# A change to a kernel

A Trainium2 kernel in Tile for eight cores. Each change is traced through the code before it is run; then its result is given, and at the end why.

## The inputs

From the reference program:

~~~python
D_MODEL = 1024
BATCH = 1
SEQ = 256
DEPTH = 2
DEC_BATCH = 1
DEC_SEQ = 1024
PAST_LEN = 256
GRID_W = 64
D_HYENA = 256
D_SCONV = 256
N_HEADS = 8
QK_NOPE = 64
QK_ROPE = 32
QK_DIM = QK_NOPE + QK_ROPE
V_DIM = 64
D_MLA = N_HEADS * V_DIM
D_MIX = D_HYENA + D_SCONV + D_MLA
Q_LORA = 256
KV_LORA = 128
ROPE_THETA = 10000.0
HY_EMB = 33
HY_BANDS = (HY_EMB - 1) // 2
HY_FF = 64
HY_FAST_DECAY = 0.3
HY_SLOW_DECAY = 1.5
HY_TARGET = 1e-2
HY_SHIFT = 0.05
D_FF = ((8 * D_MODEL) // 3 + 255) // 256 * 256
N_IN = 3 * D_HYENA + 3 * D_SCONV + Q_LORA + KV_LORA + QK_ROPE
EPS = 1e-6
Q_BLOCK = 128
kernel_name = 'hybrid_hyena_sconv_mla_diffusion_step'
~~~

The reference program's inputs, by name, type and shape, before any split over the cores:

~~~text
x_prompt: bfloat16 [1, 256, 1024]
x_sample: bfloat16 [1, 1024, 1024]
cache_ckv: bfloat16 [1, 2, 256, 128]
cache_kpe: bfloat16 [1, 2, 256, 32]
c: bfloat16 [1, 1024]
c_ctx: bfloat16 [1024]
w_mod: bfloat16 [2, 1024, 6144]
b_mod: bfloat16 [2, 6144]
g_norm1: bfloat16 [2, 1024]
w_in: bfloat16 [2, 1024, 1952]
hy_conv: bfloat16 [2, 3, 768]
hy_w1: bfloat16 [2, 33, 64]
hy_b1: bfloat16 [2, 64]
hy_freq: bfloat16 [2, 64]
hy_w2: bfloat16 [2, 64, 64]
hy_b2: bfloat16 [2, 64]
hy_w3: bfloat16 [2, 64, 512]
hy_bias: bfloat16 [2, 256]
sc_conv: bfloat16 [2, 3, 256]
g_q: bfloat16 [2, 256]
w_uq: bfloat16 [2, 256, 768]
g_kv: bfloat16 [2, 128]
w_ukv: bfloat16 [2, 128, 1024]
g_qh: bfloat16 [2, 96]
g_kh: bfloat16 [2, 96]
g_grp: bfloat16 [2, 1024]
w_out: bfloat16 [2, 1024, 1024]
g_norm2: bfloat16 [2, 1024]
w_ff_gate: bfloat16 [2, 1024, 2816]
w_ff_up: bfloat16 [2, 1024, 2816]
w_ff_down: bfloat16 [2, 2816, 1024]
~~~

## The kernel

This version passes the check below. Parts that the changes do not touch are left out, as marked.

~~~python
import math
import numpy as np
import ml_dtypes
import concourse.bass as bass
from concourse import mybir
F32 = mybir.dt.float32
BF = mybir.dt.bfloat16
HF = mybir.dt.float16
AF = mybir.ActivationFunctionType
ALU = mybir.AluOpType
AX = mybir.AxisListType
RG = [list(range(8))]
EPS = 1e-6
T = 160
# ... lines 15 to 63 left out
def kernel(tc, ins, outs):
    nc = tc.nc
    V, S, G, PE, SY = nc.vector, nc.scalar, nc.gpsimd, nc.tensor, nc.sync
# ... lines 67 to 83 left out
    wn0, wp0 = wn.copy(), wp.copy()
# ... lines 85 to 94 left out
    with ExitStack() as es:
# ... lines 96 to 109 left out
        def bc(ap, shape):
            return ap.broadcast_to(shape)
# ... lines 112 to 117 left out
        def bulk(out, in_, depth=3, gate=None):
# ... lines 119 to 123 left out
            CHAIN.append(i)
# ... lines 125 to 129 left out
        G.dma_start(out=ident[:], in_=d_id[:, :])
# ... lines 131 to 134 left out
        def load_wm(l):
            ws = []
            for hh in range(2):
                w = fp.tile([128, 8, 384], BF, tag="wmod", name="wmod", bufs=2)
                bulk(w[:], ins["w_mod"][l][:, hh * 384:(hh + 1) * 384].rearrange("(k p) n -> p k n", p=128))
                ws.append(w)
# ... lines 141 to 179 left out
        sgn = cp.tile([128, 1], F32, name="sgn")
        def load_win(l):
            wl = wi.tile([128, 8, 416], BF, tag="winl", name="winl", bufs=1)
            w = wi.tile([128, 8, 1536], BF, tag="win", name="win", bufs=1)
            src = ins["w_in"][l].rearrange("(k p) n -> p k n", p=128)
            def D(o, i):
                SY.dma_start(out=o, in_=i)
            D(wl[:], src[:, :, 1536:1952])
            for a in range(0, 1536, 384):
                D(w[:, :, a:a + 384], src[:, :, a:a + 384])
# ... lines 190 to 193 left out
        G.dma_start(out=vrow[32:44, :], in_=rows(ins["b_mod"][:, :]))
        G.dma_start(out=vrow[0:16, :], in_=rows(ins["g_norm1"][:, :]))
        G.dma_start(out=vrow[16:32, :], in_=rows(ins["g_norm2"][:, :]))
        G.dma_start(out=vrow[44:48, :], in_=rows(ins["g_q"][:, :]))
        G.dma_start(out=vrow[48:50, :], in_=ins["g_kv"][:, :])
        WM0 = load_wm(0)
        SY.dma_start(out=xin[:], in_=ins["x_sample"][0])
        SY.dma_start(out=xinp[:], in_=ins["x_prompt"][0])
        SY.dma_start(out=sgn[:], in_=d_sgn[:, :])
# ... lines 203 to 208 left out
        for l in range(2):
            uq = cp.tile([128, 2, 96], BF, name=f"uq{l}")
            SY.dma_start(out=uq[:], in_=ins["w_uq"][l].rearrange("(k p) n -> p k n", p=128))
            uqs.append(uq)
            w = cp.tile([128, 128], BF, name=f"ukv{l}")
            SY.dma_start(out=w[:], in_=ins["w_ukv"][l])
            wukv.append(w)
# ... lines 216 to 222 left out
        ET = mybir.EngineType
        hand0 = tc.manual_schedule(engines={ET.PE, ET.DVE, ET.Activation})
# ... lines 225 to 230 left out
        ors = cp.tile([128, 2], F32, name="ors")
        G.memset(ors[:], 1.0)
        orr = cp.tile([128, 2], F32, name="orr")
        ones = {}
        for n in (1024, 512, 256, 128):
            ones[n] = cp.tile([128, 128], BF, name=f"ones{n}")
            G.memset(ones[n][:], 1.0 / n)
        epst = {}
        for n in (1, 96, 128, 512):
            epst[n] = cp.tile([128, 1], F32, name=f"eps{n}")
            G.memset(epst[n][:], EPS * n)
        def table_log_exp():
            tc.keep_in_program_order(S.preload_act_table_set("natural_log_exp_and_others"))
        def rstd_of(out, in_, n=1):
            S.activation(out, in_, AF.Ln, bias=epst[n][0:out.shape[0], :])
            S.activation(out, out, AF.Exp, scale=-0.5)
        lat = pp.tile([128, LAT], HF, name="lat")
        G.memset(lat[:, 480:640], 0.0)
        gath = pp.tile([128, 10, LAT], HF, name="gath")
        G.memset(gath[:, 0, 672:704], 0.0)
        G.memset(gath[:, 9, 672:704], 0.0)
        zsend = pp.tile([128, 8, 64], HF, name="zsend")
        zrecv = pp.tile([128, 8, 64], HF, name="zrecv")
# ... lines 254 to 256 left out
        orecv = pp.tile([128, 8, 128], HF, name="orecv")
        KT = pp.tile([97, 1536], HF, name="KT")
        QT = pp.tile([97, 1280], HF, name="QT")
        VA = pp.tile([128, 12, 65], HF, name="VA")
        cT = cp.tile([128, 8, 2], HF, name="cT")
        vec = cp.tile([128, 114], F32, name="vec")
        def cond_rows():
# ... lines 264 to 274 stand in the diff
        mods, Ab = [None, None], [None, None]
        MODP = {}
        def mod_own(l, wm):
            pm = ACC()
            for m in range(6):
                for k in range(8):
                    PE.matmul(pm[:, 2 * m:2 * m + 2], wm[m // 3][:, k, (m % 3) * 128:(m % 3 + 1) * 128], cT[:, k, :], start=(k == 0), stop=(k == 7))
                yield
            MODP[l] = V.tensor_tensor(out=modp[:, l, :].rearrange("p (m g) -> p m g", g=2), in0=pm[:, 0:12].rearrange("p (m g) -> p m g", g=2),
                            in1=bc(vec[:, 102 + 6 * l:108 + 6 * l].unsqueeze(2), [128, 6, 2]), op=ALU.add)
        def mod_gather(l):
            with tc.collective(replica_groups=RG, shared_outs=[modg[:, l]], sems=1) as cc:
                (rv,) = cc.sems
                inc = cc.remote_dma_broadcast_einops(modg[:, l], modp[:, l], remote_sem=rv, repeat="R p f -> S p R f")
                cc.wait_inc(rv, inc, acquire=[modg[:, l]])
            def put():
                mod_put(l)
            return put
        def mod_put(l):
# ... lines 294 to 296 left out
            for i, (si, gi) in enumerate(((1, 0), (4, 16))):
                V.scalar_tensor_tensor(out=ab[:, i], in0=md[:, si], scalar=1.0,
                                       in1=bc(vec[:, gi + 8 * l:gi + 8 * l + 8].unsqueeze(2), [128, 8, 2]), op0=ALU.add, op1=ALU.mult)
# ... lines 300 to 304 left out
        def norm_ms(sq):
# ... lines 306 to 309 left out
            rstd_of(rstd[:], ms[:, 0:T])
            return rstd
        def warm(n):
            p = P()
            for _ in range(n):
                PE.matmul(p[:, 0:128], ones[1024][:], ones[1024][:], start=True, stop=True)
        kfs = []
        def filt_mlp():
            w2f = fp.tile([128, 128], BF, name="w2f")
            prf = fp.tile([128, 3], F32, name="prf")
            G.memset(w2f[:], 0.0)
# ... lines 321 to 325 left out
        def filt_stage(st):
# ... lines 327 to 334 left out
            for a, b in ch:
                p = P()
                PE.matmul(p[:, 0:b - a], lw[:], cur[:, a:b], start=True, stop=True)
                V.tensor_scalar(u[:, a:b], p[:, 0:b - a], prf[:, st:st + 1], prf[:, 2:3], ALU.add, ALU.mult)
            yield
            for a, b in ch:
                V.tensor_scalar(n1[:, a:b], u[:, a:b], MAGIC, -MAGIC, ALU.add, ALU.add)
            for a, b in ch:
                V.tensor_tensor(out=u[:, a:b], in0=u[:, a:b], in1=n1[:, a:b], op=ALU.subtract)
            yield
            for a, b in ch:
                S.activation(hn[:, a:b], u[:, a:b], AF.Sin, scale=2 * math.pi * (1.0 - 1e-6))
        def filt_taps(l):
            hw = fp.tile([128, 10, 2, 32], F32, tag="hw", name="hw")
            q = slice(64 * l, 64 * l + 64)
            for a, n in ((0, 8), (8, 2)):
                p = P()
                for k in range(n):
                    PE.matmul(p[:, k * 64:(k + 1) * 64], FL["h"][q, (a + k) * 128:(a + k + 1) * 128], FL["w3b"][q].rearrange("k h c -> k (h c)"), start=True, stop=True)
                V.tensor_tensor(out=hw[:, a:a + n], in0=p[:, 0:n * 64].rearrange("p (k h c) -> p k h c", k=n, h=2), in1=FL["win"][:, a:a + n], op=ALU.mult)
            pm2 = fp.tile([128, 10, 2, 64], HF, tag="pm2", name="pm2", bufs=2)
            V.tensor_tensor(out=pm2[:, :, 0, 0:32], in0=hw[:, :, 0], in1=hw[:, :, 1], op=ALU.add)
            V.tensor_tensor(out=pm2[:, :, 0, 32:64], in0=hw[:, :, 0], in1=hw[:, :, 1], op=ALU.subtract)
            V.tensor_scalar(pm2[:, :, 1], pm2[:, :, 0], sgn[:], None, ALU.mult)
            return pm2
        def filt_dft(l, pm2):
            kr = cp.tile([128, 5, 2, 32], HF, name=f"kr{l}")
            ki = cp.tile([128, 5, 2, 2, 32], HF, name=f"ki{l}")
            for a, nj, f0, nf, mat in ((0, 8, 0, 4, cs), (8, 2, 4, 1, csp)):
                tmps = []
                for i in range(2):
                    p = P()
                    for f in range(nf):
                        for k in range(nj):
                            PE.matmul(p[:, f * 128:(f + 1) * 128], mat[:, i, k, f * 128:(f + 1) * 128], pm2[:, a + k].rearrange("p b c -> p (b c)"), start=(k == 0), stop=(k == nj - 1))
                        yield
                    t_ = fp.tile([128, 512], F32, tag="kt", name="kt", bufs=2)[:].rearrange("p (f c) -> p f c", f=4)
                    V.tensor_tensor(out=t_[:, 0:nf], in0=p[:, 0:nf * 128].rearrange("p (f c) -> p f c", c=128), in1=FL["rot"][:, f0:f0 + nf, i], op=ALU.mult)
                    tmps.append(t_)
                kk = fp.tile([128, 4, 2, 2, 32], F32, tag="kk", name="kk")
                V.tensor_tensor(out=kk[:, 0:nf].rearrange("p f b h c -> p f (b h c)"), in0=tmps[0][:, 0:nf], in1=tmps[1][:, 0:nf], op=ALU.add)
                for b in range(2):
                    V.scalar_tensor_tensor(out=kr[:, f0:f0 + nf, b], in0=bc(FL["bia"][:, l].unsqueeze(1), [128, nf, 32]), scalar=1.0 / (nf * 256), in1=kk[:, 0:nf, b, 0], op0=ALU.mult, op1=ALU.add)
# ... lines 378 to 403 stand in the diff
        SY.dma_start(out=vrow2[16:52, :], in_=ins["hy_conv"][:, :, :].rearrange("l t (a b) -> (l t a) b", b=128))
        SY.dma_start(out=vrow2[52:64, :], in_=ins["sc_conv"][:, :, :].rearrange("l t (a b) -> (l t a) b", b=128))
        for a in range(0, 1536, 384):
            after(SY.dma_start(out=w0[:, :, a:a + 384], in_=win_src0[:, :, a:a + 384]), tiny)
        ckp = cp.tile([128, 4, 32], BF, name="ckp")
        SY.dma_start(out=ckp[:], in_=ins["cache_kpe"][0].rearrange("l (t p) c -> p (l t) c", p=128))
        ck = fp.tile([128, 4, 128], BF, name="ck")
# ... lines 411 to 415 left out
        warm(40)
        def norm_h(rstd, a, b, early=None):
            h = wk.tile([128, 8, T], HF, tag="h", name="h", bufs=1)
            xn = wk.tile([128, 8, T], HF, tag="xn", name="xn", bufs=1)
            def xmul(q):
                k2 = slice(2 * q, 2 * q + 2)
                V.tensor_tensor(out=xn[:, k2, 0:128], in0=x[:, k2, 0:128], in1=bc(rstd[:, 0:128].unsqueeze(1), [128, 2, 128]), op=ALU.mult)
            V.tensor_tensor(out=xn[:, :, 128:160], in0=x[:, :, 128:160], in1=bc(rstd[:, 128:160].unsqueeze(1), [128, 8, 32]), op=ALU.mult)
# ... lines 424 to 428 left out
            V.tensor_tensor(out=xn[:, :, 128:160], in0=xn[:, :, 128:160], in1=bc(a[:, :, 1:2], [128, 8, 32]), op=ALU.mult)
            V.tensor_tensor(out=h[:, :, 128:160], in0=xn[:, :, 128:160], in1=bc(b[:, :, 1:2], [128, 8, 32]), op=ALU.add)
            for q in range(4):
# ... lines 432 to 434 left out
                V.tensor_scalar(h[:, k, 0:128], xn[:, k, 0:128], a[:, k, 0:1], b[:, k, 0:1], ALU.mult, ALU.add)
                k = 2 * q + 1
                S.activation(h[:, k, 0:128], xn[:, k, 0:128], AF.Identity, scale=a[:, k, 0:1], bias=b[:, k, 0:1])
            return h
        def front_mm(l):
# ... lines 440 to 452 left out
            qv = [p[:, 0:384].rearrange("p (t c) -> p t c", t=4) for p in qb]
            AK = wk.tile([128, 768], F32, tag="mix", name="AK")[:].rearrange("p (t c) -> p t c", t=8)
            jk = wk.tile([128, 3, T], BF, tag="sql", name="jk")[:].rearrange("p a b -> p (a b)")[:, 0:384].rearrange("p (t c) -> p t c", t=4)
            rk = wk.tile([128, 8], F32, tag="qr1", name="rk")
            rq = wk.tile([128, 8], F32, tag="qr0", name="rq")
            for b in range(2):
                S.activation(AK[:, 4 * b:4 * b + 4], kv[b], AF.Square)
                V.tensor_reduce(rk[:, 4 * b:4 * b + 4], AK[:, 4 * b:4 * b + 4], AX.X, ALU.add)
            rstd_of(rk[:], rk[:], 96)
            return kv, qv, vb, AK, jk, rk, rq
        def project_in(l, rstd, WIN):
            wl, W = WIN
            if l == 0:
                h = norm_h(rstd, None, None, early=mod_put0)
            else:
                h = norm_h(rstd, Ab[l][:, 0], mods[l][:, 0])
            hbv = lat[:, 672:704].rearrange("p (k c) -> p k c", c=4)
            V.tensor_copy(hbv[:, :, 0:2], h[:, :, 0:128:127])
            V.tensor_copy(hbv[:, :, 2:4], h[:, :, 128:160:31])
            pl = P()
            pk = P()
            for i in range(3):
                for k in range(8):
# ... lines 476 to 483 stand in the diff
            for i in range(2):
                PE.matmul(msl[:, 0:T], ones[256][:], sql[:, i], start=(i == 0), stop=(i == 1))
            PE.matmul(msl[:, T:2 * T], ones[128][:], sql[:, 2], start=True, stop=True)
            S.copy(lat[0:32, 480:640], pk[0:32, 0:T])
# ... lines 488 to 497 stand in the diff
                                       in1=rl[:, 0 if i < 2 else 1], op0=ALU.mult, op1=ALU.mult)
            with tc.collective(replica_groups=RG, shared_outs=[gath[:]], sems=1) as cc:
                (rv,) = cc.sems
                inc = cc.remote_dma_broadcast_einops(gath[:, 1:9, :], lat[:], remote_sem=rv, repeat="R p f -> S p R f")
                cc.wait_inc(rv, inc, acquire=[gath[:]])
            ub = wk.tile([128, 12, 164], HF, tag="ub", name="ub")
            for g3 in range(4):
                if l == 0 and g3 == 1:
                    gains()
                    cl = context_latents()
                    next(cl)
                    pm2s.append(filt_taps(0))
                if l == 0 and g3 == 2:
                    next(cl)
# ... lines 512 to 531 left out
                def evac(g3=g3, pvw=pvw):
                    S.copy(ub[:, 3 * g3:3 * g3 + 3, 1:129], pvw[:, :, 0:128])
# ... lines 534 to 548 left out
        G.memset(zsend[:], 0.0)
        G.memset(ysend[:], 0.0)
        G.memset(osend[:], 0.0)
        G.memset(KT[96:97, :], 1.0)
        G.memset(VA[:, :, 64:65], 1.0)
        gqk, M1, M2 = [], [], []
        def gains():
            for l in range(2):
                gf = cp.tile([128, 2, 96], F32, name=f"gqk{l}")
# ... lines 558 to 561 left out
                gqk.append(gf)
            V.tensor_scalar(gkv[:], vec[:, 100:102], 128 ** 0.5, None, ALU.mult)
        def rope_tables():
            for l in range(2):
                gf = gqk[l]
                m1 = cp.tile([128, 2, 8, 32], F32, name=f"m1_{l}")
                m2 = cp.tile([128, 2, 8, 32], F32, name=f"m2_{l}")
                for j in (1, 0):
                    G.tensor_tensor(out=m1[:, j], in0=rope[:, :, 0], in1=bc(gf[:, j, 64:96].unsqueeze(1), [128, 8, 32]), op=ALU.mult)
                    for h in range(2):
                        for a in range(2):
                            o = a * 16 + h * 8
                            oo = a * 16 + (1 - h) * 8
                            G.tensor_tensor(out=m2[:, j, :, o:o + 8], in0=rope[:, :, 1, o:o + 8],
                                            in1=bc(gf[:, j, 64 + oo:72 + oo].unsqueeze(1), [128, 8, 8]), op=ALU.mult)
                M1.append(m1)
                M2.append(m2)
        gkv = cp.tile([128, 2], F32, name="gkv")
        cxT = cp.tile([128, 4, 128], HF, name="cxT")
        def context_latents():
            sqc = fp.tile([128, 1280], F32, tag="fu", name="sqc")[:, 0:512].rearrange("p (t c) -> p t c", t=4)
            S.activation(sqc, ck[:], AF.Square)
            rsc = fp.tile([128, 4], F32, name="rsc")
            V.tensor_reduce(rsc[:], sqc, AX.X, ALU.add)
            rstd_of(rsc[:], rsc[:], 128)
            cn = fp.tile([128, 4, 128], HF, name="cn")
            V.tensor_tensor(out=cn[:], in0=ck[:], in1=bc(rsc[:].unsqueeze(2), [128, 4, 128]), op=ALU.mult)
            yield
# ... lines 590 to 592 left out
            for l in range(2):
                S.activation(cxT[:, 2 * l:2 * l + 2], ptc[:, l * 256:(l + 1) * 256].rearrange("p (t c) -> p t c", t=2), AF.Copy, scale=gkv[:, l:l + 1])
            yield
        def plain_norm(src, n, l, js, name):
# ... lines 597 to 599 left out
            S.activation(a[:, 0:n], src, AF.Square)
            V.tensor_reduce(r[:, 0:n], a[:, 0:n], AX.X, ALU.add)
            rstd_of(r[:, 0:n], r[:, 0:n], 96)
            V.tensor_tensor(out=a[:, 0:n], in0=src, in1=bc(r[:, 0:n].unsqueeze(2), [128, n, 96]), op=ALU.mult)
            for i, j in enumerate(js):
                V.tensor_tensor(out=o[:, 2 * i:2 * i + 2], in0=a[:, 2 * i:2 * i + 2], in1=bc(gqk[l][:, j].unsqueeze(1), [128, 2, 96]), op=ALU.mult)
            return o
        def context_keys(l):
# ... lines 608 to 613 left out
            S.copy(VA[:, 10:12, 0:64], pm[:, 192:320].rearrange("p (t c) -> p t c", t=2))
            def put():
                pt = PH()
                for i in range(2):
                    PE.transpose(pt[0:96, i * 128:(i + 1) * 128], o[:, i, :], ident16[:])
                S.copy(KT[0:96, 1280:1536], pt[0:96, 0:256])
# ... lines 620 to 625 left out
        def conv(dst, src, base, tile_i, stride, E=None):
# ... lines 627 to 630 left out
            E.tensor_scalar(dst, src[:, 0:162], wv(0), None, ALU.mult)
            E.scalar_tensor_tensor(out=dst, in0=src[:, 1:163], scalar=wv(1), in1=dst, op0=ALU.mult, op1=ALU.add)
            E.scalar_tensor_tensor(out=dst, in0=src[:, 2:164], scalar=wv(2), in1=dst, op0=ALU.mult, op1=ALU.add)
        def front(l, open_wa, banks, ub, edges):
            puts = [edges(0)]
            kv, qv, vb, AK, jk, rk, rq, evac = banks
            AQ = wk.tile([128, 2, T], F32, tag="rl", name="AQ")[:].rearrange("p a b -> p (a b)")[:, 0:256].rearrange("p (t c) -> p t c", t=8)
            OK = wk.tile([128, 8, T], HF, tag="ymix", name="OK")[:].rearrange("p a b -> p (a b)")[:, 0:768].rearrange("p (t c) -> p t c", t=8)
            OQ = wk.tile([128, 8, T], HF, tag="xn", name="OQ", bufs=1)[:].rearrange("p a b -> p (a b)")[:, 0:768].rearrange("p (t c) -> p t c", t=8)
            cv = wk.tile([128, 6, 162], HF, tag="cv", name="cv")
            gt = wk.tile([128, 2, 162], HF, tag="scv", name="gt")
            zz = wk.tile([128, 2, 162], HF, tag="zz", name="zz")
            for t_ in range(4):
                S.activation(jk[:, t_ % 4], qv[t_ // 4][:, t_ % 4], AF.Square, accum_out=rq[:, t_:t_ + 1])
            for b in range(2):
                V.tensor_tensor(out=AK[:, 4 * b:4 * b + 4], in0=kv[b], in1=bc(rk[:, 4 * b:4 * b + 4].unsqueeze(2), [128, 4, 96]), op=ALU.mult)
# ... lines 647 to 654 stand in the diff
                else:
                    tt = wk.tile([128, 8, T], HF, tag="h", name="qt", bufs=1)[:].rearrange("p a b -> p (a b)").bitcast(F32)
                t1, t2 = (tt[:, 256 * i:256 * i + 256].rearrange("p (t c) -> p t c", t=8) for i in range(2))
                G.tensor_tensor(out=t1, in0=a, in1=M1[l][:, j], op=ALU.mult)
                xs_ = a.rearrange("p t (a h i) -> p t a h i", a=2, h=2)
                ts_ = t2.rearrange("p t (a h i) -> p t a h i", a=2, h=2)
                ms_ = M2[l][:, j].rearrange("p t (a h i) -> p t a h i", a=2, h=2)
                for h in range(2):
                    V.tensor_tensor(out=ts_[:, :, :, h], in0=xs_[:, :, :, 1 - h], in1=ms_[:, :, :, h], op=ALU.mult)
                if j:
                    V.tensor_tensor(out=o[:, :, 0:64], in0=AK[:, :, 0:64], in1=bc(gqk[l][:, 1, 0:64].unsqueeze(1), [128, 8, 64]), op=ALU.mult)
                V.tensor_tensor(out=o[:, :, 64:96], in0=t1, in1=t2, op=ALU.add)
            def qk_put(src, dst):
                for t0 in (0, 4):
                    pt = PH()
                    for i in range(4):
                        PE.transpose(pt[0:96, i * 128:(i + 1) * 128], src[:, t0 + i, :], ident16[:])
                    (V.tensor_copy if t0 == 4 else S.copy)(dst[0:96, t0 * 128:(t0 + 4) * 128], pt[0:96, 0:512])
            def pool_tap(tap):
                c = 48 + 18 * l + tap * 6 + 4
                wv2 = bc(vec[:, c:c + 2].unsqueeze(2), [128, 2, 162])
                dst = cv[:, 4:6] if tap == 0 else gt[:]
                G.tensor_tensor(out=dst, in0=ub[:, 4:6, tap:tap + 162], in1=wv2, op=ALU.mult)
                if tap:
                    G.tensor_tensor(out=cv[:, 4:6], in0=cv[:, 4:6], in1=gt[:], op=ALU.add)
# ... lines 680 to 685 stand in the diff
            puts[0]()
            evac()
            pool_tap(0)
            pool_tap(1)
            pool_tap(2)
            conv(cv[:, 2], ub[:, 2], 48 + 18 * l, 2, 6)
            conv(cv[:, 3], ub[:, 3], 48 + 18 * l, 3, 6)
            edges(1)()
            S.copy(VA[:, 0:8, 0:64], vb[:, 0:512].rearrange("p (t c) -> p t c", t=8))
            wa = open_wa()
            zp4 = wa.tile([128, 2, 128], HF, tag="zp4", name="zp4")
            glp = wa.tile([128, 5, 256], HF, tag="glp", name="glp")
            for b_ in (2, 3, 0, 1):
                G.tensor_copy(glp[:, b_].rearrange("p (r t) -> p r t", r=8), gath[:, 1:9, b_ * T + 128:b_ * T + 160])
            G.tensor_copy(glp[:, 4].rearrange("p (r t) -> p r t", r=8), gath[:, 1:9, 640:672])
            def hyena_in():
                V.tensor_tensor(out=zz[:], in0=cv[:, 2:4], in1=cv[:, 4:6], op=ALU.mult)
                for j in range(2):
                    V.tensor_copy(zp4[:, j].rearrange("p (r t) -> p r t", r=4), bc(zz[:, j, 130:162].unsqueeze(1), [128, 4, 32]))
                yield
# ... lines 706 to 709 left out
                S.copy(zsend[:, :, 0:32], pz[:, 0:256].rearrange("p (s c) -> p s c", s=8))
                S.activation(zsend[:, :, 32:64], pzp[:, 0:256].rearrange("p (s c) -> p s c", s=8), AF.Copy, scale=mskt[:])
                with tc.collective(replica_groups=RG, shared_outs=[zrecv[:]], sems=1) as cc:
                    (rv,) = cc.sems
                    inc = cc.remote_dma_broadcast_einops(zrecv[:], zsend[:], remote_sem=rv, rearrange="R p S f -> S p R f")
                    cc.wait_inc(rv, inc, acquire=[zrecv[:]])
                yield
            return wa, cv, hyena_in, glp
        def prompt_qkv(l, wa, glp):
            pm = P()
            for i in range(2):
                c = slice(i * 128, (i + 1) * 128)
                PE.matmul(pm[:, i * 96:i * 96 + 64], glp[:, 2, c], wukv[l][:, 0:64], start=True, stop=True)
                PE.matmul(pm[:, i * 96 + 64:i * 96 + 96], glp[0:32, 3, c], ident[0:32, 0:32], start=True, stop=True)
                for k in range(2):
                    PE.matmul(pm[:, 192 + i * 96:288 + i * 96], glp[:, k, c], uqs[l][:, k, :], start=(k == 0), stop=(k == 1))
                PE.matmul(pm[:, 384 + i * 64:448 + i * 64], glp[:, 2, c], wukv[l][:, 64:128], start=True, stop=True)
            o = wk.tile([128, 8, T], HF, tag="ymix", name="pno")[:].rearrange("p a b -> p (a b)")[:, 0:384].rearrange("p (t c) -> p t c", t=4)
# ... lines 728 to 748 stand in the diff
            mx = wa.tile([128, 4, 3], F32, tag="mx", name="mx", bufs=3)
            nm = wa.tile([128, 4], HF, tag="nm", name="nm", bufs=3)
            spans = [(0, 512), (512, 1024), (1280, 1536)] if half < 2 else [(1024, 1280)]
            n = 0
            for i, qt in enumerate(qts):
                for j, (a, b) in enumerate(spans):
                    p = P()
                    PE.matmul(p[:, 0:b - a], QT[0:96, qt * 128:(qt + 1) * 128], KT[0:96, a:b], start=True, stop=True)
                    V.tensor_reduce(mx[:, i, j:j + 1], p[:, 0:b - a], AX.X, ALU.max)
                    for g in fill.get(n, ()):
                        next(g, None)
                    n += 1
            V.tensor_reduce(nm[:, 0:nq], mx[:, 0:nq, 0:len(spans)], AX.X, ALU.max, negate=True)
            def put():
                pr_ = P()
                for i in range(nq):
                    PE.matmul(pr_[96:97, i * 128:(i + 1) * 128], nm[:, i:i + 1], ident[:], start=True, stop=True)
                q0 = qts[0] * 128
                S.copy(QT[96:97, q0:q0 + nq * 128], pr_[96:97, 0:nq * 128])
                yield
            return put()
        def attend(half, wa):
            q0 = 512 * half
            if half < 2:
# ... lines 773 to 779 left out
                for ki, t_ in enumerate(ks):
                    p = P()
                    PE.matmul(p[:, 0:512], KT[0:97, t_ * 128:(t_ + 1) * 128], QT[0:97, q0:q0 + 512], start=True, stop=True)
                    pt_ = wa.tile([128, 512], HF, tag="pt", name="pt", bufs=4)
                    S.activation(pt_[:], p[:, 0:512], AF.Exp)
                    pend.append((ki, t_, pt_))
                    if len(pend) > 3:
                        pv()
                    yield
                while pend:
                    pv()
                yield
                ov = o[:, 0:260].rearrange("p (s c) -> p s c", s=4)
                rec = wa.tile([128, 4, 1], F32, tag="rec", name="rec", bufs=2)
                V.reciprocal(rec[:], ov[:, :, 64:65])
                V.tensor_tensor(out=osend[:, 4 * half:4 * half + 4, 0:64], in0=ov[:, :, 0:64], in1=bc(rec[:], [128, 4, 64]), op=ALU.mult)
                return
            pts = []
            for t_ in (8, 9):
                p = P()
                PE.matmul(p[:, 0:256], KT[0:97, t_ * 128:(t_ + 1) * 128], QT[0:97, q0:q0 + 256], start=True, stop=True)
                pt_ = wa.tile([128, 256], HF, tag="pt2", name="pt2", bufs=2)
                S.activation(pt_[:, 0:256], p[:, 0:256], AF.Exp)
                pts.append((pt_, t_))
                yield
            for hh in range(2):
                o = ACC()
                for i in range(4):
                    s_ = 4 * hh + i
                    for ki, (pt_, t_) in enumerate(pts):
                        PE.matmul(o[0:32, i * 65:(i + 1) * 65], pt_[:, s_ * 32:(s_ + 1) * 32], VA[:, t_, :], start=(ki == 0), stop=(ki == 1))
                ov = o[0:32, 0:260].rearrange("p (s c) -> p s c", s=4)
                rec = wa.tile([128, 4, 1], F32, tag="rec", name="rec", bufs=2)
                V.reciprocal(rec[0:32], ov[:, :, 64:65])
# ... lines 814 to 821 stand in the diff
                for f in range(n):
                    for i in range(2):
                        for k in range(8):
                            lt = mat[:, i, k if n == 4 else k // 4, f * 128:(f + 1) * 128]
                            PE.matmul(p[:, (2 * f + i) * 64:(2 * f + i + 1) * 64], lt, zx[:, k, pr_i], start=(k == 0), stop=(k == 7))
                    yield
        def long_conv_mul(l, wa, banks, Ys):
            kr, ki = kfs[l]
            for pr_i, (f0, n) in enumerate(((0, 4), (4, 1))):
                zv = banks[pr_i][:, 0:n * 128].rearrange("p (f i c) -> p f i c", f=n, i=2)
                A_ = wa.tile([128, 512], F32, tag="hyA", name="hyA", bufs=1)[:, 0:512].rearrange("p (f i c) -> p f i c", f=4, i=2)
                B_ = wa.tile([128, 512], F32, tag="hyB", name="hyB", bufs=1)[:, 0:512].rearrange("p (f i c) -> p f i c", f=4, i=2)
# ... lines 834 to 836 left out
                Y = wa.tile([128, 4, 2, 64], HF, tag="hyY", name="hyY", bufs=2)
                for i in range(2):
                    V.tensor_tensor(out=Y[:, 0:n, i], in0=A_[:, 0:n, i], in1=B_[:, 0:n, 1 - i], op=ALU.add)
                Ys.append(Y)
                yield
        def long_conv_out(l, wa, Ys):
            for pr_i, (n, mat) in enumerate(((4, cs), (1, csp))):
# ... lines 844 to 846 left out
                for t_ in range(8):
                    idx = 0
                    for f in range(n):
                        for i in range(2):
                            if t_ == 4 and f == 0 and i == 0:
                                yield
# ... lines 853 to 860 left out
                yb = wa.tile([128, 8, 32], F32, tag="yb", name="yb")
                S.activation(yb[0:m], pvw[:, :, 1], AF.Copy, scale=sgn[0:m, :])
                V.tensor_tensor(out=ysend[0:m, :, oc:oc + 32], in0=pvw[:, :, 0], in1=yb[0:m], op=ALU.add)
                yield
        def pool_conv(dst, src, base, stride, tmp):
            for tap in range(3):
                c = base + tap * stride
                w = bc(vec[:, c:c + 2].unsqueeze(2), [128, 2, 162])
                G.tensor_tensor(out=tmp if tap else dst, in0=src[:, :, tap:tap + 162], in1=w, op=ALU.mult)
                if tap:
                    G.tensor_tensor(out=dst, in0=dst, in1=tmp, op=ALU.add)
        def short_conv(l, ub, cv, res):
# ... lines 873 to 875 left out
            G.tensor_tensor(out=pc_[:], in0=ub[:, 8:10], in1=ub[:, 10:12], op=ALU.mult)
            sc = wk.tile([128, 2, 162], HF, tag="scv", name="scv")
            pool_conv(sc[:], pc_[:], 84 + 6 * l, 2, tmp)
            yield
            mix = wk.tile([128, 768], F32, tag="mix", name="mix")[:, 0:4 * T].rearrange("p (a t) -> p a t", a=4)
            for c0, c1, uo in ((0, 128, 0), (128, 160, 130)):
                G.tensor_tensor(out=mix[:, 2:4, c0:c1], in0=sc[:, :, uo:uo + c1 - c0], in1=ub[:, 6:8, uo + 1:uo + 1 + c1 - c0], op=ALU.mult)
# ... lines 883 to 885 left out
            def grp_norm_a(j):
                V.tensor_tensor(out=sqm[:, 2 * j:2 * j + 2], in0=mix[:, 2 * j:2 * j + 2], in1=mix[:, 2 * j:2 * j + 2], op=ALU.mult)
                msg = P()
                for i in range(2):
                    PE.matmul(msg[:, 0:T], ones[256][:], sqm[:, 2 * j + i], start=(i == 0), stop=(i == 1))
                rg = rgs[j] = wk.tile([128, T], F32, tag="rstd", name="rg", bufs=2)
                rstd_of(rg[:], msg[:, 0:T])
            def grp_norm_b(j):
                rg = rgs[j]
                for i in range(2):
                    c = 32 + 8 * l + 2 * j + i
                    V.scalar_tensor_tensor(out=ymix[:, 2 * j + i], in0=mix[:, 2 * j + i], scalar=vec[:, c:c + 1], in1=rg[:], op0=ALU.mult, op1=ALU.mult)
            res.extend([ymix, mix, grp_norm_a, grp_norm_b])
            yield
        def final_quarter(q):
# ... lines 901 to 903 left out
            S.copy(fs[:, q], pf[:, 0:256])
# ... lines 905 to 909 left out
        for l in range(2):
# ... lines 911 to 913 left out
            else:
# ... lines 915 to 917 left out
                with tc.manual_schedule(engines={ET.PE, ET.DVE, ET.Activation}):
                    ub, edges, banks = project_in(1, norm_ms(sq), WIN)
            if l == 0:
                later_loads()
                WM1 = load_wm(1)
            hand = tc.manual_schedule(engines={ET.PE, ET.DVE, ET.Activation, ET.Pool})
            hand.__enter__()
            wa_es = ExitStack()
            def open_wa():
                wi_es.close()
# ... lines 928 to 968 stand in the diff
                (rv,) = cc.sems
# ... lines 970 to 985 stand in the diff
            yc = wa.tile([128, 2, 256], HF, tag="yc", name="yc")
            V.tensor_copy(yc[:, 0].rearrange("p (r c) -> p r c", r=8), yrecv[:, :, 0:32])
            V.tensor_copy(yc[0:32, 1].rearrange("p (r c) -> p r c", r=8), yrecv[0:32, :, 32:64])
            for j in range(2):
                PE.transpose(py[:, j * T:j * T + 128], yc[:, 0, j * 128:(j + 1) * 128], ident16[:])
                PE.transpose(py[:, j * T + 128:(j + 1) * T], yc[0:32, 1, j * 128:(j + 1) * 128], ident16[0:32, 0:32])
# ... lines 992 to 999 stand in the diff
                pass
            with tc.collective(replica_groups=RG, shared_outs=[orecv[:]], sems=1) as cc:
# ... lines 1002 to 1009 stand in the diff
                fes.close()
                wf = es.enter_context(tc.sbuf_pool(name="ffw", bufs=1, reuse_waits="tile"))
            wo = wf.tile([128, 8, 1024], BF, tag="wo", name="wo", bufs=1)
            for i in range(2):
                bulk(wo[:, 4 * i:4 * i + 4], ins["w_out"][l][512 * i:512 * i + 512].rearrange("(k p) n -> p k n", p=128), gate=GATE[l])
            GU, WD = [], []
            for g in range(11):
# ... lines 1017 to 1020 left out
                D(w[:, :, 1], ins["w_ff_up"][l][:, c].rearrange("(k p) n -> p k n", p=128))
                GU.append(w)
                w = wf.tile([128, 2, 1024], BF, tag="wd", name="wd", bufs=4)
                D(w[:], ins["w_ff_down"][l][c, :].rearrange("(k p) n -> p k n", p=128))
                WD.append(w)
            accs = [ACC(), ACC(), ACC()]
            def acc_of(m):
                return accs[m % 3][:, (m // 3) * T:(m // 3 + 1) * T]
# ... lines 1029 to 1042 stand in the diff
                PE.transpose(po[:, j * T + 128:(j + 1) * T], on[0:32, 1, j * 128:(j + 1) * 128], ident16[0:32, 0:32])
            for j in range(4):
                c = 8 * l + 4 + j
                if j % 2:
                    V.tensor_scalar(ymix[:, 4 + j], po[:, j * T:(j + 1) * T], gat[:, c:c + 1], None, ALU.mult)
                else:
                    S.activation(ymix[:, 4 + j], po[:, j * T:(j + 1) * T], AF.Copy, scale=gat[:, c:c + 1])
            hand.__exit__(None, None, None)
            sq = squares_new()
            for m in range(8):
                for k in (4, 5, 6, 7):
                    PE.matmul(acc_of(m), wo[:, k, m * 128:(m + 1) * 128], ymix[:, k], start=False, stop=(k == 7), skip_group_check=True)
                for c0, c1, g in GR:
                    V.scalar_tensor_tensor(out=x[:, m, c0:c1], in0=acc_of(m)[:, c0:c1], scalar=md[:, 2, m, g:g + 1], in1=x[:, m, c0:c1], op0=ALU.mult, op1=ALU.add)
                S.activation(sq[:, m], x[:, m], AF.Square)
# ... lines 1058 to 1071 left out
            for g in range(11):
# ... lines 1073 to 1081 left out
                ffa.append(a_)
# ... lines 1083 to 1091 left out
            if l == 0:
                table_log_exp()
                mod_gather(1)()
# ... lines 1095 to 1100 left out
            for m in range(8):
# ... lines 1102 to 1105 left out
                for c0, c1, g in GR:
                    V.scalar_tensor_tensor(out=dst[:, m, c0:c1], in0=acc_of(m)[:, c0:c1], scalar=md[:, 5, m, g:g + 1], in1=x[:, m, c0:c1], op0=ALU.mult, op1=ALU.add)
                if l == 0:
                    S.activation(sq[:, m], x[:, m], AF.Square)
# ... lines 1110 to 1125 left out
~~~

## The check

Each version is built for the chip and then run in the instruction-level simulator with its race detector on. The run must end, and the outputs must be finite and agree with the reference within bounds. A version can fail by a data race, a semaphore race, a deadlock, NaN or inf, wrong values, a read of memory that it has not written, or a refusal by the build. The simulator fills memory that was never written with NaN and refuses most reads of bytes that still belong to an earlier tile. Tile gives a tile its slot at its first write; tiles of one tag take their slots in the order in which the code first writes them, while other ready work may be reordered; a deadlock over slots is found when the kernel is built.

## Change 1, to the kernel above

~~~diff
--- before.py
+++ after.py
@@ -264,11 +264,13 @@
             pc = PH()
             PE.transpose(pc[:, 0:16], csl[:], ident16[0:16, 0:16])
             V.tensor_copy(cT[:].rearrange("p k g -> p g k"), pc[:, 0:16].rearrange("p (g k) -> p g k", g=2))
+            yield
             pv = PB()
             PE.transpose(pv[:, 0:50], vrow[:, :], ident[0:50, 0:50])
             V.tensor_copy(vec[:, 0:32], pv[:, 0:32])
             V.tensor_copy(vec[:, 102:114], pv[:, 32:44])
             V.tensor_copy(vec[:, 96:102], pv[:, 44:50])
+            yield
         gat = cp.tile([128, 16], F32, name="gat")
         modp = cp.tile([128, 2, 12], F32, name="modp")
         modg = cp.tile([128, 2, 8, 12], F32, name="modg")
@@ -378,26 +380,30 @@
                     for i in range(2):
                         G.tensor_scalar(ki[:, f0:f0 + nf, i, b], kk[:, 0:nf, b, 1], 1.0 if i != b else -1.0, None, ALU.mult)
             kfs.append((kr, ki))
-        cond_rows()
+        cr = cond_rows()
+        next(cr)
         filt_mlp()
         st0 = filt_stage(0)
         next(st0)
+        next(cr)
         next(st0)
+        warm(24)
         for _ in st0:
             pass
         pxs, pxp = PB(), PB()
         for k in range(8):
             PE.transpose(pxs[:, k * 128:(k + 1) * 128], xin[:, k * 128:(k + 1) * 128], ident[:])
             PE.transpose(pxp[:, k * 32:(k + 1) * 32], xinp[:, k * 128:(k + 1) * 128], ident[0:32, 0:32])
-        for _ in mod_own(0, WM0):
-            pass
-        mod_put0 = mod_gather(0)
         V.tensor_copy(x[:, :, 0:128], pxs[:].rearrange("p (k t) -> p k t", k=8))
         V.tensor_copy(x[:, :, 128:160], pxp[:, 0:256].rearrange("p (k t) -> p k t", k=8))
         for q in range(2):
             S.activation(sq[:, 4 * q:4 * q + 4], x[:, 4 * q:4 * q + 4], AF.Square)
+        for _ in mod_own(0, WM0):
+            pass
+        mod_put0 = mod_gather(0)
         st1 = filt_stage(1)
-        next(st1)
+        for _ in st1:
+            pass
         table_log_exp()
         tiny = SY.dma_start(out=vrow2[0:16, :], in_=rows(ins["g_grp"][:, :]))
         after(tiny, MODP[0])
@@ -476,8 +482,6 @@
                     PE.matmul(pl[:, i * T:(i + 1) * T], wl[:, k, i * 128:(i + 1) * 128], h[:, k, :], start=(k == 0), stop=(k == 7))
             for k in range(8):
                 PE.matmul(pk[0:32, 0:T], wl[:, k, 384:416], h[:, k, :], start=(k == 0), stop=(k == 7))
-            if l == 0:
-                next(st1)
             sql = wk.tile([128, 3, T], BF, tag="sql", name="sql")
             S.activation(sql[:].rearrange("p a b -> p (a b)"), pl[:, 0:480], AF.Square)
             msl = P()
@@ -488,10 +492,6 @@
             S.copy(lat[:, 640:672], pl[:, 448:480])
             rl = wk.tile([128, 2, T], F32, tag="rl", name="rl")
             rstd_of(rl[:].rearrange("p a b -> p (a b)"), msl[:, 0:2 * T])
-            if l == 0:
-                for _ in st1:
-                    pass
-                table_log_exp()
             for i in range(3):
                 gcol = 96 + 2 * l + i if i < 2 else 100 + l
                 GATE[l] = V.scalar_tensor_tensor(out=lat[:, i * T:(i + 1) * T], in0=pl[:, i * T:(i + 1) * T], scalar=vec[:, gcol:gcol + 1],
@@ -647,8 +647,6 @@
             for t_ in range(4, 8):
                 S.activation(jk[:, t_ % 4], qv[t_ // 4][:, t_ % 4], AF.Square, accum_out=rq[:, t_:t_ + 1])
             rstd_of(rq[:], rq[:], 96)
-            for t_ in range(8):
-                S.activation(OQ[:, t_, 0:64], qv[t_ // 4][:, t_ % 4, 0:64], AF.Copy, scale=rq[:, t_:t_ + 1])
             def rope(j, a, o):
                 if j:
                     tt = squares_new()[:].rearrange("p a b -> p (a b)").bitcast(F32)
@@ -680,6 +678,8 @@
             rope(1, AK[:, :, 64:96], OK)
             for b in range(2):
                 V.tensor_tensor(out=AQ[:, 4 * b:4 * b + 4], in0=qv[b][:, :, 64:96], in1=bc(rq[:, 4 * b:4 * b + 4].unsqueeze(2), [128, 4, 32]), op=ALU.mult)
+            for t_ in range(8):
+                S.activation(OQ[:, t_, 0:64], qv[t_ // 4][:, t_ % 4, 0:64], AF.Copy, scale=rq[:, t_:t_ + 1])
             rope(0, AQ, OQ)
             qk_put(OK, KT)
             qk_put(OQ, QT)
@@ -728,21 +728,20 @@
             a = wk.tile([128, 768], F32, tag="mix", name="pna")[:, 0:384].rearrange("p (t c) -> p t c", t=4)
             r = wk.tile([128, 4], F32, tag="pnr", name="pnr")
             src = pm[:, 0:384].rearrange("p (t c) -> p t c", t=4)
-            S.activation(a, src, AF.Square)
+            for i in range(4):
+                S.activation(a[:, i], src[:, i], AF.Square, accum_out=r[:, i:i + 1])
             S.copy(VA[:, 8:10, 0:64], pm[:, 384:512].rearrange("p (t c) -> p t c", t=2))
-            yield
-            V.tensor_reduce(r[:], a, AX.X, ALU.add)
             rstd_of(r[:], r[:], 96)
-            yield
-            V.tensor_tensor(out=a, in0=src, in1=bc(r[:].unsqueeze(2), [128, 4, 96]), op=ALU.mult)
+            for i in range(4):
+                S.activation(a[:, i], src[:, i], AF.Copy, scale=r[:, i:i + 1])
             for i, j in enumerate((1, 0)):
-                V.tensor_tensor(out=o[:, 2 * i:2 * i + 2], in0=a[:, 2 * i:2 * i + 2], in1=bc(gqk[l][:, j].unsqueeze(1), [128, 2, 96]), op=ALU.mult)
+                G.tensor_tensor(out=o[:, 2 * i:2 * i + 2], in0=a[:, 2 * i:2 * i + 2], in1=bc(gqk[l][:, j].unsqueeze(1), [128, 2, 96]), op=ALU.mult)
             yield
             pt = PH()
             for i in range(4):
                 PE.transpose(pt[0:96, i * 128:(i + 1) * 128], o[:, i, :], ident16[:])
-            V.tensor_copy(KT[0:96, 1024:1280], pt[0:96, 0:256])
-            V.tensor_copy(QT[0:96, 1024:1280], pt[0:96, 256:512])
+            S.copy(KT[0:96, 1024:1280], pt[0:96, 0:256])
+            S.copy(QT[0:96, 1024:1280], pt[0:96, 256:512])
         def scores_max(half, wa, fill):
             qts = [4 * half + i for i in range(4)] if half < 2 else [8, 9]
             nq = len(qts)
@@ -814,8 +813,8 @@
                 V.tensor_tensor(out=osend[0:32, 4 * hh:4 * hh + 4, 64:128], in0=ov[:, :, 0:64], in1=bc(rec[0:32], [32, 4, 64]), op=ALU.mult)
         def long_conv_in(l, wa, banks):
             zx = wa.tile([128, 1024], HF, tag="zx", name="zx")[:].rearrange("p (r a c) -> p r a c", r=8, a=2)
-            V.tensor_copy(zx[:, :, :, 0:32], zrecv[:].rearrange("p r (a c) -> p r a c", a=2))
-            V.tensor_scalar(zx[:, :, :, 32:64], zrecv[:].rearrange("p r (a c) -> p r a c", a=2), sgn[:], None, ALU.mult)
+            S.copy(zx[:, :, :, 0:32], zrecv[:].rearrange("p r (a c) -> p r a c", a=2))
+            S.activation(zx[:, :, :, 32:64], zrecv[:].rearrange("p r (a c) -> p r a c", a=2), AF.Copy, scale=sgn[:])
             yield
             for pr_i, (n, mat) in enumerate(((4, cs), (1, csp))):
                 p = banks[pr_i] = (ACC if pr_i == 0 else P)()
@@ -928,41 +927,40 @@
                 return wa_es.enter_context(tc.sbuf_pool(name=f"attn{l}", bufs=1, side="right", reuse_waits="tile"))
             wa, cv, hyena_in, glp = front(l, open_wa, banks, ub, edges)
             hand.__exit__(None, None, None)
-            hand = tc.manual_schedule(engines={ET.PE, ET.DVE, ET.Activation})
+            hand = tc.manual_schedule(engines={ET.PE, ET.DVE, ET.Activation, ET.Pool})
             hand.__enter__()
             hy = hyena_in()
             if l == 0:
                 d0, mo = filt_dft(0, pm2_0), mod_own(1, WM1)
                 fa = {n: [d0] for n in range(12)}
-                fa[1] = [hy]
-                fa[3] = [hy]
+                for n in range(6, 12):
+                    fa[n].append(mo)
             else:
-                fa = {1: [hy], 3: [hy]}
+                fa = {n: [] for n in range(12)}
+            fa[5] = [hy]
+            fa[7].append(hy)
             put0 = scores_max(0, wa, fa)
             res = []
             scg = short_conv(l, ub, cv, res)
-            next(scg)
             banks, Ys = {}, []
             lci, pq, at0 = long_conv_in(l, wa, banks), prompt_qkv(l, wa, glp), attend(0, wa)
             mul = long_conv_mul(l, wa, banks, Ys)
             lco = long_conv_out(l, wa, Ys)
             fb = {n: [] for n in range(12)}
-            for n, gs in {0: [pq], 1: [], 2: [put0, pq, lci], 3: [lci], 4: [lci, at0, pq], 5: [lci, at0], 6: [lci, at0], 7: [lci, at0],
-                          8: [mul, at0, pq], 9: [mul, at0], 10: [at0], 11: [lco, at0]}.items():
+            for n, gs in {0: [pq], 2: [put0, scg], 3: [lci, at0], 4: [lci, at0, pq], 5: [lci, at0], 6: [lci, at0], 7: [lci, at0],
+                          8: [lci, at0], 9: [mul, at0], 10: [mul, at0], 11: [at0]}.items():
                 fb[n].extend(gs)
             if l == 0:
                 fb[0].append(d0)
-                fb[1].append(d0)
+                fb[1].extend([d0, d0])
             put1 = scores_max(1, wa, fb)
-            next(scg)
-            for _ in range(2):
-                next(lco)
-                next(at0)
+            next(lco)
+            next(at0)
             put2 = scores_max(2, wa, {})
             next(put1)
-            if l == 0:
-                for _ in d0:
-                    pass
+            next(lco)
+            for _ in at0:
+                pass
             for _ in lco:
                 pass
             with tc.collective(replica_groups=RG, shared_outs=[yrecv[:]], sems=1) as cc:
@@ -970,16 +968,15 @@
                 inc = cc.remote_dma_broadcast_einops(yrecv[:], ysend[:], remote_sem=rv, rearrange="R p S f -> S p R f")
                 cc.wait_inc(rv, inc, acquire=[yrecv[:]])
             next(put2)
-            for _ in at0:
-                pass
+            next(scg)
             ymix, mix, grp_norm_a, grp_norm_b = res
-            if l == 0:
-                for _ in mo:
-                    pass
-                d1 = filt_dft(1, filt_taps(1))
+            grp_norm_a(1)
             at1, at2 = attend(1, wa), attend(2, wa)
             for _ in range(10):
                 next(at1)
+            grp_norm_b(1)
+            if l == 0:
+                d1 = filt_dft(1, filt_taps(1))
             next(at2)
             next(at2)
             py = PH()
@@ -992,8 +989,6 @@
             pyv = py[:, 0:2 * T].rearrange("p (j t) -> p j t", j=2)
             V.tensor_tensor(out=mix[:, 0:2, 0:128], in0=pyv[:, :, 0:128], in1=cv[:, 0:2, 0:128], op=ALU.mult)
             V.tensor_tensor(out=mix[:, 0:2, 128:160], in0=pyv[:, :, 128:160], in1=cv[:, 0:2, 130:162], op=ALU.mult)
-            grp_norm_a(1)
-            grp_norm_a(0)
             for _ in at1:
                 pass
             for _ in at2:
@@ -1002,8 +997,21 @@
                 (rv,) = cc.sems
                 inc = cc.remote_dma_broadcast_einops(orecv[:], osend[:], remote_sem=rv, rearrange="R p S f -> S p R f")
                 cc.wait_inc(rv, inc, acquire=[orecv[:]])
-            grp_norm_b(1)
+            on = wa.tile([128, 1024], HF, tag="zx", name="on")[:].rearrange("p (i c) -> p i c", i=2)
+            def own_attn_norm():
+                osq = wa.tile([128, 512], F32, tag="hyA", name="osq", bufs=1)[:, 0:512].rearrange("p (r c) -> p r c", r=8)
+                osp = wa.tile([128, 512], F32, tag="hyB", name="osp", bufs=1)[0:32, 0:512].rearrange("p (r c) -> p r c", r=8)
+                S.activation(osq, orecv[:, :, 0:64], AF.Square, accum_out=ors[:, 0:1])
+                V.scalar_tensor_tensor(out=osp, in0=orecv[0:32, :, 64:128], scalar=1.0, in1=orecv[0:32, :, 64:128], op0=ALU.mult, op1=ALU.mult, accum_out=ors[0:32, 1:2])
+                rstd_of(orr[:], ors[:], 512)
+                V.tensor_scalar(on[:, 0].rearrange("p (r c) -> p r c", r=8), orecv[:, :, 0:64], orr[:, 0:1], None, ALU.mult)
+                V.tensor_scalar(on[0:32, 1].rearrange("p (r c) -> p r c", r=8), orecv[0:32, :, 64:128], orr[0:32, 1:2], None, ALU.mult)
+            grp_norm_a(0)
             grp_norm_b(0)
+            if l == 0:
+                for _ in range(5):
+                    next(d1)
+            own_attn_norm()
             if l == 0:
                 for _ in d1:
                     pass
@@ -1029,14 +1037,6 @@
             for k in (2, 3, 0, 1):
                 for m in range(8):
                     PE.matmul(acc_of(m), wo[:, k, m * 128:(m + 1) * 128], ymix[:, k], start=(k == 2 and m < 3), stop=False, skip_group_check=True)
-            on = wa.tile([128, 1024], HF, tag="zx", name="on")[:].rearrange("p (i c) -> p i c", i=2)
-            osq = wa.tile([128, 512], F32, tag="hyA", name="osq", bufs=1)[:, 0:512].rearrange("p (r c) -> p r c", r=8)
-            osp = wa.tile([128, 512], F32, tag="hyB", name="osp", bufs=1)[0:32, 0:512].rearrange("p (r c) -> p r c", r=8)
-            S.activation(osq, orecv[:, :, 0:64], AF.Square, accum_out=ors[:, 0:1])
-            V.scalar_tensor_tensor(out=osp, in0=orecv[0:32, :, 64:128], scalar=1.0, in1=orecv[0:32, :, 64:128], op0=ALU.mult, op1=ALU.mult, accum_out=ors[0:32, 1:2])
-            rstd_of(orr[:], ors[:], 512)
-            V.tensor_scalar(on[:, 0].rearrange("p (r c) -> p r c", r=8), orecv[:, :, 0:64], orr[:, 0:1], None, ALU.mult)
-            V.tensor_scalar(on[0:32, 1].rearrange("p (r c) -> p r c", r=8), orecv[0:32, :, 64:128], orr[0:32, 1:2], None, ALU.mult)
             po = PH()
             for j in range(4):
                 PE.transpose(po[:, j * T:j * T + 128], on[:, 0, j * 128:(j + 1) * 128], ident16[:])
~~~

### Trace

1. The hunks in order.
 - `cond_rows` becomes a generator with two yields: `cT`, then `vec`.
 - Prologue: `next(cr)` twice, `warm(24)`, `mod_own(0)` and its gather after the squares, `st1` drained at once.
 - `project_in`: the two `st1` steps and one `table_log_exp()` are removed.
 - `front`: the `OQ[:, t_, 0:64]` copies move below `AQ`.
 - `prompt_qkv`: squares with `accum_out`, scaling on ScalarE, gains on GpSimd, one yield instead of three.
 - `long_conv_in`: `zx` is written by ScalarE.
 - Layer body: Pool joins the manual schedule; `fa` and `fb` are rebuilt; the drains of `d0` and `mo` are deleted; `scg` and `grp_norm_a/b` move.
 - `on`, `osq`, `osp` move into `own_attn_norm()` before the `wo` matmuls.

2. `cond_rows`. Is `vec` complete before its first printed reader? The first `next(cr)` runs through the `cT` copy, and the second, after `next(st0)`, runs through `V.tensor_copy(vec[:, 96:102], pv[:, 44:50])`. `mod_own(0, WM0)` reads `vec[:, 102:108]` and `cT` later. The columns are therefore written. `filt_mlp` lines 321 to 325 are left out.

3. `st1`. `filt_stage` has two yields, and `for _ in st1` now runs it to the end, so `hn` exists before `filt_taps(0)` in `gains()` time. Its `AF.Sin` comes before `table_log_exp()`, and the later Ln/Exp work follows. Removing the second `table_log_exp()` leaves no Sin after the remaining one, so the table set in force is right.

4. `OQ`. Its first write moves behind `rope(1, AK...)` and `AQ`. Tag `xn` was last held by `norm_h`'s `xn`, whose readers precede `front`. `rope(0, AQ, OQ)` writes only columns 64:96 and `qk_put(OQ, QT)` follows both. `OK` and `OQ` use different tags.

5. `prompt_qkv`. Per i, `accum_out=r[:, i:i+1]` fills the four columns of `r`; `rstd_of(r, r, 96)` then reads them, and four `AF.Copy` calls with `scale=r[:, i:i+1]` write `a`. Is the GpSimd multiply legal? Its inputs are `a` (SBUF, tag `mix`) and `gqk` (SBUF), its output `o` (SBUF); no PSUM operand reaches GpSimd, which the Trainium skill's PSUM page forbids. All reads of `pm` now stand before the yield. Steps needed: two. `fb[0]` gives one and `fb[4]` the second, which writes `KT` and `QT` columns 1024:1280, before `scores_max(2, ...)` reads them.

6. `lci`. It yields once after `zx`, four times for pr_i 0 (n = 4) and once for pr_i 1: six yields, with every matmul before the last of them. It is stepped at `fb` n = 3, 4, 5, 6, 7, 8, six times. Both `banks` entries are complete at n = 8. `mul` has two yields and is stepped at 9 and 10, appending both `Ys`. `lco` starts after `put1` and is later drained. The counts fit.

7. `hy`. The first step at `fa[5]` writes `zz` and `zp4`; the second at `fa[7]` runs the transposes, `zsend` and the collective into `zrecv`. `lci` reads `zrecv` in the next score pass. For l = 1, `fa = {n: [] ...}` makes `fa[7].append(hy)` valid.

8. `d0`, whose final drain was deleted. For nf = 4 and two i, there are eight yields; for nf = 1, two more: ten, then the tail with `kfs.append`. So eleven steps are needed. `fa` holds `d0` at every n from 0 to 11 except 5, which `fa[5] = [hy]` overwrites: eleven steps. At n = 11 the generator ends and `kfs[0]` exists. The three extra steps in `fb` use `next(g, None)` and do nothing. Deleting this drain is harmless.

9. `mo`, whose drain was deleted too. Does the same hold? `mod_own` reads

 `for m in range(6):` … `yield`
 `MODP[l] = V.tensor_tensor(out=modp[:, l, :]...`

 There is one yield per m, six in all, and the only write of `modp[:, 1]` stands after the last. Seven steps are needed.
 `for n in range(6, 12): fa[n].append(mo)` places it at n = 6, 7, 8, 9, 10, 11. `scores_max(0)` has 4 query tiles times 3 spans, so n runs 0 to 11.
 First trip, n = 6: m = 0, columns 0:2, yield. Middle, n = 9: m = 3, columns 6:8, yield. Last, n = 11: m = 5, columns 10:12, yield. The generator stops there, with `pm` complete and unread.

10. Does anything step `mo` a seventh time? `fb` contains `pq`, `put0`, `scg`, `lci`, `at0`, `mul` and, for l = 0, `d0`; no `mo`. The block `for _ in mo: pass` is removed and no added line replaces it. The passing code drained `mo` fully there, so an unseen unchanged step of it would have had nothing left to do. The printed lines give six steps.

11. Consequence. At the end of layer 0, `mod_gather(1)()` runs `cc.remote_dma_broadcast_einops(modg[:, l], modp[:, l], ...)` with l = 1. The source is `modp[:, 1]`, twelve fp32 per partition. `modp` is a `cp` tile whose only printed writer is `mod_own`, and only the l = 0 half was written. The send therefore reads bytes that nothing wrote, on every core and every schedule. The NaN fill would travel through `modg` and the layer-1 modulation into x.

12. Remaining places. `scg`: step one at `fb[2]`, step two before `ymix, ... = res`; `grp_norm_a(1)` reads `mix[:, 2:4]`, written by that second step, while `mix[:, 0:2]` is filled from `py` before `grp_norm_a(0)`. `at0` starts at n = 3, after `put0` at n = 2 wrote `QT[96:97, 0:512]`. `on` reuses tag `zx` after the long convolution's reads; `osq` and `osp` reuse `hyA` and `hyB` after `mul`; all follow the `orecv` wait. `d1` takes five steps and is then drained. PSUM slot counts for `P` and `ACC` are left out, so no deadlock claim is made.

13. Weighing. The one certain fault is the missing seventh step of `mo`. The unwritten read precedes any NaN it spreads, so the forecast is a read of never-written memory, with NaN as the nearest rival label.

Verdict before the run: it reads memory that it has not written, or goes out of bounds (chance of passing: 4 in 100).

### Result

The version read memory that it had not written, or went out of bounds.

~~~text
concourse.bass_interp.WorkerFailure: Worker process crashed during simulation: 1 (exit code 1), 2 (exit code 1), 3 (exit code 1), 4 (exit code 1), 5 (exit code 1), 6 (exit code 1), 7 (exit code 1), 8 (exit code 1)
Worker 1 raised RuntimeError: Attempt to read data for sbuf tensor modp_221 (id: 60) accessed memory that's uninitialized
(The other workers' errors are in this exception's `raised`, and on stderr.)
~~~

## Trying a fix

Steps 9 to 11 found it. Tile modp_221 is `modp`; worker 1 read its unwritten layer-1 half, because `mo` gets six of seven steps. A seventh at `fb[0]` writes it and finishes reading `pm` before `lci` and `at0` start at `fb[3]`.

~~~diff
--- before.py
+++ after.py
@@ -952,5 +952,5 @@
                 fb[n].extend(gs)
             if l == 0:
-                fb[0].append(d0)
+                fb[0].extend([d0, mo])
                 fb[1].extend([d0, d0])
             put1 = scores_max(1, wa, fb)
~~~

`fa` makes all six groups of matmuls, and `fb[0]` now runs `mo` past its last yield, so the add writes all twelve columns of `modp[:, 1]` before `mod_gather(1)`. `next(g, None)` accepts the end of the generator. The new VectorE read keeps `pm` longer, but stands before later accumulator users. The crash may have hidden a layer-1 fault or a wrong value; the printed counts show none, so passing is likely. Chance of passing: 88 in 100.

The patched version passed the check.

The pass confirms that the seventh step cures the fault and that no second one shows under the check; the patched version was not run on a chip. The message names no half of `modp`; that comes from the code. "finishes reading `pm` before" claims too much: `fb[0]` puts the add earlier in the traced order, and no printed line makes `lci` or `at0` wait for its end. The patch takes nothing of the change back.

## Why change 1 failed

The deciding rule is Python's: a generator runs no code past the yield at which its last step stopped, so a statement after the last of six yields needs a seventh step. In the kernel before change 1, `for _ in mo: pass` ran `mod_own` to its end whatever the number of earlier steps. The refusal of bytes never written is the simulator's.

A chip would be harmed too (not run): the broadcast would send whatever SBUF held as layer 1's modulation, since no instruction computes it there.

The trace in hindsight. The forecast was right, and steps 9 to 11 decided it. All eight workers crashed, which agrees with "on every core", though only worker 1's error is printed.

Step 3 is false in "the remaining one": two printed `table_log_exp()` calls remain, one after `st1` and one before `mod_gather(1)()`. No printed Sin follows either, so its close stands as far as the printed lines go.

Step 7's "runs the transposes" rests on left-out lines, and step 12 leaves PSUM slot counts open. The failing version reached the simulator, so its build had found no deadlock over slots; the patched version, which keeps the same reordering, passed the whole check. Step 8's eleven steps for `d0` recount correctly. Step 1 is loose on `on`: the `on = wa.tile(...)` line stands just before `own_attn_norm()`, and only its writes are inside; nothing in the verdict rests on that.

To carry over. When a change deletes the loop that drains a generator, count its yields against the steps still scheduled, and add one for any code after the last yield.
